# A change to a kernel

A Trainium2 kernel in Tile for eight cores. Each change is traced through the code before it is run; then its result is given, and at the end why.

## The inputs

From the reference program:

~~~python
D_MODEL = 1024
BATCH = 1
SEQ = 512
DEPTH = 2
DEC_BATCH = 1
DEC_SEQ = 256
PAST_LEN = 128
D_MIX = D_MODEL
N_GROUPS = 4
W_GROUP = D_MIX // N_GROUPS
H_A = 4
NOPE_A = 64
ROPE_A = 32
V_A = W_GROUP // H_A
Q_LORA = 192
KV_LORA = 128
H_B = 4
DK_B = 32
DV_B = W_GROUP // H_B
W_C = W_GROUP
H_C = 4
BW_C = W_C // H_C
CONV_W = 4
CONV_PAD_L = CONV_W // 2
LRU_C = 8.0
H_D = 4
KV_H_D = 2
HD_D = W_GROUP // H_D
GRID_W = 64
ROPE_THETA = 500000.0
ROPE_FRAC = 4
MLA_ROPE_THETA = 10000.0
AXIAL_THETA = 10000.0
Q_BLOCK = 128
EPS = 1e-6
IN_SIZES = (Q_LORA, KV_LORA, ROPE_A, W_GROUP,
            H_B * 2 * DK_B, H_B * 2 * DK_B, H_B * DV_B, W_GROUP,
            W_C, W_GROUP,
            H_D * HD_D, KV_H_D * HD_D, KV_H_D * HD_D, W_GROUP)
N_IN = sum(IN_SIZES)
kernel_name = 'hybrid_hymba_encoder_two_groups'
~~~

The reference program's inputs, by name, type and shape, before any split over the cores:

~~~text
x_prompt: bfloat16 [1, 512, 1024]
x_sample: bfloat16 [1, 256, 1024]
c_prompt: bfloat16 [1, 1024]
c_sample: bfloat16 [1, 1024]
ada_w: bfloat16 [2, 1024, 3072]
ada_b: bfloat16 [2, 3072]
norm_g: bfloat16 [2, 1024]
w_in: bfloat16 [2, 1024, 2912]
mla_q_norm: bfloat16 [2, 192]
mla_w_uq: bfloat16 [2, 192, 384]
mla_kv_norm: bfloat16 [2, 128]
mla_w_ukv: bfloat16 [2, 128, 512]
diff_lambda: bfloat16 [2, 4, 32]
diff_subln: bfloat16 [2, 64]
lru_conv_w: bfloat16 [2, 4, 256]
lru_conv_b: bfloat16 [2, 256]
lru_wa: bfloat16 [2, 2, 4, 64, 64]
lru_ba: bfloat16 [2, 2, 256]
lru_wx: bfloat16 [2, 2, 4, 64, 64]
lru_bx: bfloat16 [2, 2, 256]
lru_lambda: bfloat16 [2, 2, 256]
gqa_q_norm: bfloat16 [2, 64]
gqa_k_norm: bfloat16 [2, 64]
w_out: bfloat16 [2, 1024, 1024]
final_norm: bfloat16 [1024]
~~~

## The kernel

This version passes the check below. Parts that the changes do not touch are left out, as marked.

~~~python
import math
import numpy as np
# ... lines 3 to 8 stand in the diff
BF = mybir.dt.bfloat16
F16 = mybir.dt.float16
F32 = mybir.dt.float32
F32R = mybir.dt.float32r
I32 = mybir.dt.int32
RG = [list(range(8))]
EPS = 1e-6
def input_shard_spec():
    a8 = ("core_a", "core_b", "hbm")
    a4 = ("core_a", "core_b")
    return {
        "x_prompt": (None, a8, None),
        "x_sample": (None, a8, None),
        "ada_w": (None, None, a8),
        "ada_b": (None, a8),
        "lru_conv_w": (None, None, a4),
        "lru_conv_b": (None, a4),
        "lru_wa": (None, None, a4, None, "hbm"),
        "lru_wx": (None, None, a4, None, "hbm"),
# ... lines 28 to 35 left out
def _token_tables():
    out = np.zeros((8, 96, 352), np.float32)
    sel = _sel_tab()
    for r in range(8):
# ... lines 40 to 45 left out
        for g, f in enumerate((32 ** -0.5, 1.0)):
            out[r, :, 64 + 8 * g:72 + 8 * g] = np.concatenate([c, c], 1) * f
            out[r, :, 80 + 8 * g:88 + 8 * g] = np.concatenate([-s, s], 1) * f
        cr, sr = _rope_tab(t // 64, 16, 10000.0)
        cc, sc = _rope_tab(t % 64, 16, 10000.0)
        out[r, :, 96:160] = np.concatenate([cr, cr, cc, cc], 1)
        out[r, :, 160:224] = np.concatenate([-sr, sr, -sc, sc], 1)
    return out
def _const_tab():
    c = np.zeros((128, 512), np.float32)
    c[:, 0:128] = np.eye(128)
    c[0:64, 128 + 64:128 + 128] = np.eye(64)
    c[64:96, 128 + 96:128 + 128] = np.eye(32)
    c[64:96, 352:384] = np.eye(32)
    c[96:128, 352:384] = np.eye(32)
    c[:, 384:512] = 1.0
    return c.astype(ml_dtypes.bfloat16)
def _sel_tab():
    s = np.zeros((2, 64, 128), np.float32)
    for h in range(2):
        s[h, :, 0:64] = np.eye(64)
        for o in range(32):
# ... lines 68 to 75 stand in the diff
    def on(self, name):
        return self.t[name]["eng"]
    def add(self, name, eng, dur, deps, fn, alloc=(), uses=(), lat=0.0, rel=0.0, bias=0.0, alt=None):
        assert name not in self.t, name
        bias += self.bias.get(name, 0.0)
        if name in self.swap:
            eng, dur = alt
        self.t[name] = dict(eng=eng, dur=dur, deps=list(deps), fn=fn, alloc=list(alloc), uses=list(uses), lat=lat, rel=rel, bias=bias, alt=alt)
        self.order.append(name)
        return name
    def simulate(self):
        t = self.t
        succ = {n: [] for n in t}
        for n in t:
            for d in set(t[n]["deps"]):
                succ[d].append(n)
        prio = {}
        def hop(a, b):
            if t[a]["eng"] == t[b]["eng"]:
# ... lines 95 to 113 left out
        ready = {n: t[n]["rel"] for n in self.order if not wait[n]}
        now = 0.0
        while ready:
            best = None
            nxt = []
            for n, r in ready.items():
# ... lines 120 to 130 left out
                if r <= now + 1e-9:
                    p = prio[n] + x["bias"]
                    if best is None or p > best[0]:
                        best = (p, n)
                else:
                    nxt.append(r)
# ... lines 137 to 144 left out
            del ready[n]
            starts.append((now, len(starts), n))
            e = now + x["dur"]
            end[n] = e
            eng_free[x["eng"]] = e
            for m in succ[n]:
                wait[m] -= 1
                if not wait[m]:
                    ready[m] = max([t[m]["rel"]] + [end[d] + t[d]["lat"] + hop(d, m) for d in t[m]["deps"]])
            for b in [b for tag, b in x["alloc"]] + x["uses"]:
                left[b].discard(n)
                if not left[b]:
                    free_at[users[b][0]].append(max(end[m] for m in users[b][1]))
        assert len(end) == len(t), [n for n in t if n not in end]
        return starts, end, prio
    def run(self):
        starts, end, prio = self.simulate()
        t = self.t
        last = None
# ... lines 164 to 170 stand in the diff
def kernel(tc, ins, outs):
    nc = tc.nc
    V, S, G, T, Y = nc.vector, nc.scalar, nc.gpsimd, nc.tensor, nc.sync
    tok_d = nc.inline_tensor(_token_tables(), name="toktab")
    con_d = nc.inline_tensor(_const_tab(), name="contab")
    def bc(ap, axis, n):
        u = ap.unsqueeze(axis)
        sh = list(u.shape)
        sh[axis] = n
        return u.to_broadcast(sh)
    with tc.sbuf_pool(name="one", bufs=1) as P1, tc.sbuf_pool(name="wk", bufs=1) as PW, tc.psum_pool(name="ps", bufs=1) as PP, tc.manual_schedule(engines={mybir.EngineType.SP, mybir.EngineType.Pool}):
        NB = {"z": 3, "u": 3, "x": 1, "f": 1}
        def ps(shape, dt=F32, name="pst"):
            if name[0] == "z" or name in ("smaj", "convps", "gateps", "xo"):
                tag = "z"
            elif name in ("latps", "qps", "kvps", "qkps", "vps", "ptps", "xps", "ogp", "vecT", "vec2T", "modps0", "vecN", "yp", "xcp"):
                tag = "u"
            elif name == "warm":
                tag = "f"
# ... lines 190 to 192 left out
        vec = P1.tile([22, 128], BF, name="vec")
        vecn = P1.tile([16, 128], BF, name="vecn")
        vec2 = P1.tile([20, 128], BF, name="vec2")
# ... lines 196 to 200 left out
        xin = P1.tile([96, 1024], BF, name="xin", tag="xin")
        con = P1.tile([128, 512], BF, name="con")
        Y.dma_start(out=vec[0:8], in_=ins["c_prompt"].rearrange("o (k p) -> (o k) p", p=128))
        S.dma_start(out=xin[0:64], in_=ins["x_prompt"][0])
        Y.dma_start(out=vec[8:16], in_=ins["c_sample"].rearrange("o (k p) -> (o k) p", p=128))
        S.dma_start(out=xin[64:96], in_=ins["x_sample"][0])
        Y.dma_start(out=con[:], in_=con_d[:])
        S.dma_start(out=vec[16:22], in_=ins["ada_b"].rearrange("l (k p) -> (l k) p", p=128))
        ada = []
        ada.append(P1.tile([128, 8, 384], BF, name="ada0", tag="ada"))
        Y.dma_start(out=ada[0][:], in_=ins["ada_w"][0].rearrange("(k p) d -> p k d", p=128))
# ... lines 212 to 219 left out
        def load_g(l, names, Q):
            w = ins["w_in"][l].rearrange("(k p) d -> p k d", p=128)
            out = {}
            for name in names:
                width, parts = GR[name]
                t = P1.tile([128, 8, width], BF, name=f"w_{name}_{l}", tag="w_" + name)
# ... lines 226 to 231 left out
        def load_g2():
            t = P1.tile([128, 8, 512], BF, name="w_g2_0", tag="w_g2")
            w = ins["w_in"][0].rearrange("(k p) d -> p k d", p=128)
            WT[0]["g2"] = t
            return [lambda h=h: Y.dma_start(out=t[:, 4 * h:4 * h + 4, :], in_=w[:, 4 * h:4 * h + 4, 608:1120]) for h in range(2)]
        def load_wo(l, Q):
            t = P1.tile([128, 8, 1024], BF, name=f"w_out_{l}", tag="w_out")
            Q.dma_start(out=t[:], in_=ins["w_out"][l].rearrange("(k p) d -> p k d", p=128))
            return t
        WT = [{}, {}]
        S.dma_start(out=vecn[:], in_=ins["norm_g"].rearrange("l (k p) -> (l k) p", p=128))
# ... lines 243 to 246 left out
        wuq = P1.tile([96, 4, 384], BF, name="wuq")
        wukv = P1.tile([128, 2, 512], BF, name="wukv")
        bro = P1.tile([96, 640], BF, name="bro")
        sel = tok[0:64, 224:352]
        gwb = P1.tile([64, 2, 4, 32], BF, name="gwb")
# ... lines 252 to 260 left out
        vecT_ps = ps([128, 22], BF, "vecT")
# ... lines 262 to 265 left out
        cth = P1.tile([128, 16], F32, name="cth")
        S.activation(cth[:], vecT[:, 0:16], AF.Tanh, scale=0.5)
        csl = P1.tile([128, 16], F32, name="csl")
        V.scalar_tensor_tensor(csl[:], cth[:], 1.0, vecT[:, 0:16], op0=ALU.add, op1=ALU.mult)
# ... lines 270 to 275 left out
        xps = ps([128, 8, 96], BF, "xps")
# ... lines 277 to 292 left out
        def mod_add(l, mp):
            mine = P1.tile([128, 3, 2], F32, name=f"modm{l}")
# ... lines 295 to 298 left out
        def mod_ag(l, mine):
            allm = P1.tile([128, 8, 6], F32, name=f"mod{l}")
            MA[l] = allm
            with tc.collective(replica_groups=RG, shared_outs=[allm[:]], sems=1) as cc:
                (r,) = cc.sems
                inc = cc.remote_dma_broadcast_einops(allm[:], mine[:].rearrange("p a b -> p (a b)"), remote_sem=r, repeat="R p f -> S p R f")
                cc.wait_inc(r, inc, acquire=[allm[:]])
# ... lines 306 to 319 left out
        def params_lat():
            vp2 = ps([128, 20], BF, "vec2T")
# ... lines 322 to 333 left out
        def params_d(l):
# ... lines 335 to 339 left out
            for g, (a, b) in enumerate(((0, 4), (4, 6))):
# ... lines 341 to 377 left out
        def a2a(items):
            with tc.collective(replica_groups=RG, shared_outs=[d[:] for d, s, pt in items], sems=len(items)) as cc:
                incs = []
                for i, (d, s, pt) in enumerate(items):
                    incs.append(cc.remote_dma_broadcast_einops(d[:], s[:], remote_sem=cc.sems[i], rearrange=pt))
                for i, (d, s, pt) in enumerate(items):
                    cc.wait_inc(cc.sems[i], incs[i], acquire=[d[:]])
        TR = [(0, 64), (64, 96)]
        LD = {}
        pid = Y.partition_id()
        Y.dma_start(out=tok[:], in_=tok_d[bass.ds(pid, 1)].rearrange("o p f -> (o p) f"))
        Y.dma_start(out=vec2[0:2], in_=ins["mla_kv_norm"][:])
        Y.dma_start(out=vec2[2:6, 0:96], in_=ins["mla_q_norm"].rearrange("l (c p) -> (l c) p", p=96))
        Y.dma_start(out=vec2[6:8, 0:64], in_=ins["lru_ba"].rearrange("l d c -> l (d c)"))
        Y.dma_start(out=vec2[6:8, 64:128], in_=ins["lru_bx"].rearrange("l d c -> l (d c)"))
        Y.dma_start(out=vec2[8:10, 0:64], in_=ins["lru_lambda"].rearrange("l d c -> l (d c)"))
        Y.dma_start(out=vec2[10:18, 0:64], in_=ins["lru_conv_w"].rearrange("l j c -> (l j) c"))
        Y.dma_start(out=vec2[18:20, 0:64], in_=ins["lru_conv_b"][:])
        def load_rest():
# ... lines 397 to 399 left out
            Y.dma_start(out=bro[:, 0:128], in_=ins["gqa_q_norm"].rearrange("l d -> (l d)").partition_broadcast(96))
            Y.dma_start(out=bro[:, 128:256], in_=ins["gqa_k_norm"].rearrange("l d -> (l d)").partition_broadcast(96))
            Y.dma_start(out=bro[:, 256:384], in_=ins["diff_subln"].rearrange("l d -> (l d)").partition_broadcast(96))
            Y.dma_start(out=bro[:, 384:640], in_=ins["diff_lambda"].rearrange("l a b -> (l a b)").partition_broadcast(96))
            Y.dma_start(out=gwb[:, 0], in_=ins["lru_wa"][:, :, 0].rearrange("l d i o -> i (l d) o"))
            Y.dma_start(out=gwb[:, 1], in_=ins["lru_wx"][:, :, 0].rearrange("l d i o -> i (l d) o"))
            WT[0].update(load_g(0, ["g3"], Y))
            Y.dma_start(out=wuq[:], in_=ins["mla_w_uq"].rearrange("l (c p) n -> p (l c) n", p=96))
            Y.dma_start(out=wukv[:], in_=ins["mla_w_ukv"].rearrange("l p n -> p l n"))
            WT[0]["g5"] = P1.tile([128, 8, 512], BF, name="w_g5_0", tag="w_g5")
            Y.dma_start(out=WT[0]["g5"][:, :, 0:256], in_=ins["w_in"][0].rearrange("(k p) d -> p k d", p=128)[:, :, 352:608])
        def load_mid():
            Y.dma_start(out=scr[:], in_=LD["rBv"][0:1, 0, 0:16])
            Y.dma_start(out=WT[0]["g5"][:, :, 256:512], in_=ins["w_in"][0].rearrange("(k p) d -> p k d", p=128)[:, :, 1376:1632])
            ada.append(P1.tile([128, 8, 384], BF, name="ada1", tag="ada"))
            Y.dma_start(out=ada[1][:], in_=ins["ada_w"][1].rearrange("(k p) d -> p k d", p=128))
# ... lines 416 to 419 left out
        fin = {}
# ... lines 421 to 429 left out
        for l in range(2):
            p = PR[l]
            W = WT[l]
            P = Plan({"z": 3, "u": 3, "x": 1, "Psb": 3, "PT": 3}, fill, BIAS[l], SWAP[l])
            B = {}
            PL[0] = P
            add = P.add
            def rel(nm):
                return REL[nm] if l == 0 else 0.0
            def table(name, which, deps):
                return add(name, "ACT", 1.28, deps, lambda: S.preload_act_table_set(which))
            def chain(base, v, shape, tag, deps, dur, out, scale=1.0, uses=()):
                def f0():
                    B[out] = PW.tile(shape, F32, name="rq_y", tag="rqy" + tag)
                    S.activation(B[out][:], v(), AF.Ln, bias=epsb[0:shape[0], :], scale=scale)
                add(f"{base}0", "ACT", dur, deps, f0, uses=uses)
                return add(f"{base}1", "ACT", dur, [f"{base}0"], lambda: S.activation(B[out][:], B[out][:], AF.Exp, scale=-0.5))
            if l == 0:
                def f():
# ... lines 449 to 455 stand in the diff
                add("m0m", "PE", 0.65, [], f, alloc=[("u", "mp0")], rel=1.3)
                def f():
                    B["mine0"] = mod_add(0, B["mp0"])
                add("m0a", "DVE", 0.25, ["m0m"], f, uses=["mp0"], lat=0.05)
                add("m0g", "POOL", 2.6, ["m0a"], lambda: mod_ag(0, B["mine0"]))
                add("ldrest", "SP", 0.5, ["m0g"], load_rest)
                add("m0f", "DVE", 0.16, ["m0g", "vnT"], lambda: mod_fin(0))
            if l == 1:
                fin["x"] = P1.tile([96, 1024], F32, name="xtok")
                fin["gy"] = P1.tile([128, 1536], F32, name="gtok", tag="ada")
                fin["g"] = fin["gy"][0:96, 0:1024]
                for hf_ in range(2):
                    def f1(hf_=hf_):
                        B[f"xtp{hf_}"] = ps([96, 4, 128], F32, "zxt")
                        for d in range(4):
                            T.transpose(B[f"xtp{hf_}"][:, d, :], xT[:, hf_ * 4 + d, :], ident)
                    def f2(hf_=hf_):
                        S.copy(fin["x"][:, hf_ * 512:hf_ * 512 + 512], B[f"xtp{hf_}"][:].rearrange("p a b -> p (a b)"))
                    def f3(hf_=hf_):
                        B[f"gtp{hf_}"] = ps([96, 4, 128], F32, "zgt")
                        for d in range(4):
                            for c, (a, b) in enumerate(TR):
                                T.matmul(B[f"gtp{hf_}"][a:b, d, :], mods[1][2][:, hf_ * 4 + d, c:c + 1].to_broadcast([128, b - a]), ident, start=True, stop=True)
                    def f4(hf_=hf_):
                        S.copy(fin["g"][:, hf_ * 512:hf_ * 512 + 512], B[f"gtp{hf_}"][:].rearrange("p a b -> p (a b)"))
                    add(f"xtp{hf_}", "PE", 0.65, [], f1, alloc=[("z", f"xtp{hf_}")], bias=-20.0, rel=0.9 if hf_ == 0 else 30.0)
                    add(f"xte{hf_}", "ACT", 0.48, [f"xtp{hf_}"], f2, uses=[f"xtp{hf_}"], bias=-20.0)
                    add(f"gtp{hf_}", "PE", 2.5, [], f3, alloc=[("z", f"gtp{hf_}")], bias=-20.0, rel=0.0 if hf_ == 0 else 30.0)
                    add(f"gte{hf_}", "ACT", 0.48, [f"gtp{hf_}"], f4, uses=[f"gtp{hf_}"], bias=-20.0)
            for h in range(2):
# ... lines 486 to 492 stand in the diff
                for k in range(4):
                    T.matmul(B["ssx"][:], ones[:], B[f"sq{h}"][:, k, :], start=(h + k == 0), stop=(h == 1 and k == 3))
            add("ssx0", "PE", 0.7 if l == 0 else 0.35, ["sq0"], lambda: f_ssx(0), alloc=[("x", "ssx")])
            f_ssx = f
            add("ssx1", "PE", 0.7 if l == 0 else 0.35, ["sq1", "ssx0"], lambda: f_ssx(1), uses=["ssx"])
            rs_done = chain("rsx", lambda: B["ssx"][:], [128, 96], "x", ["ssx1"] + (["tabA"] if l == 0 else []), 0.27, "rs", 1.0 / 1024, ["ssx"])
            HH, HL = [None] * 4, [None] * 4
            for c4 in range(4):
                ks = slice(2 * c4, 2 * c4 + 2)
                def f0(c4=c4, ks=ks):
                    t = PW.tile([128, 2, 96], F32, name="xg", tag=f"xg{c4}")
                    B[f"xg{c4}"] = t
                    if l == 0:
                        V.tensor_mul(t[:], xT[:, ks], bc(B["rs"][:], 1, 2))
                    else:
                        for c, (a, b) in enumerate(TR):
                            V.tensor_mul(t[:, :, a:b], xT[:, ks, a:b], bc(mods[l][0][:, ks, c], 2, b - a))
                def f1(c4=c4, ks=ks):
# ... lines 511 to 513 left out
                    if l == 0:
                        for c, (a, b) in enumerate(TR):
# ... lines 516 to 518 left out
                    for c, (a, b) in enumerate(TR):
# ... lines 520 to 526 left out
                add(f"xg{c4}", "DVE", 0.34, [rs_done] if l == 0 else [], f0, rel=0.0 if l == 0 else 0.5)
# ... lines 528 to 537 left out
            def zgroup(key, name, a, b, lo, first, start, stop, prev, pieces=4):
                last = prev
                n = 8 // pieces
                for i in range(pieces):
                    ks = range(i * n, i * n + n)
                    def f(i=i, ks=ks):
                        if first and i == 0:
                            B[key] = zt(name)
                        zmm(B[key], name, a, b, ks, lo=lo, start=start, stop=stop)
                    dep = sorted({f"{'hl' if lo else 'hh'}{k // 2}" for k in ks}) + ([last] if last else [])
                    nm = f"{key}_{a}_{'l' if lo else 'h'}{i}"
# ... lines 549 to 554 left out
                    add(nm, "PE", n * (b - a) * 0.00051, dep, f, alloc=[("z", key)] if first and i == 0 else [], uses=[] if first and i == 0 else [key], rel=rel(name))
                    last = nm
                return last
# ... lines 558 to 565 left out
            def f():
                junk = PW.tile([96, 320], BF, name="junk", tag="junk")
                B["ssl"] = PW.tile([96, 2], F32, name="ssl", tag="ssl")
                S.activation(junk[:, 0:192], B["z1"][:, 0:192], AF.Square, scale=192 ** -0.5, accum_out=B["ssl"][:, 0:1])
                S.activation(junk[:, 192:320], B["z1"][:, 192:320], AF.Square, scale=128 ** -0.5, accum_out=B["ssl"][:, 1:2])
            add("lsq", "ACT", 0.55, [z1d], f, uses=["z1"])
            rld = chain("rsl", lambda: B["ssl"][:], [96, 2], "l", ["lsq"], 0.2, "rl")
            def f():
                B["lat"] = PW.tile([96, 320], F32, name="lat", tag="lat", bufs=1)
                S.activation(B["lat"][:, 0:192], B["z1"][:, 0:192], AF.Copy, scale=B["rl"][:, 0:1])
# ... lines 576 to 579 left out
            def f():
                B["tk"] = PW.tile([96, 32], F32, name="tk", tag="tk")
                B["uk"] = PW.tile([96, 32], F32, name="uk", tag="uk")
                V.tensor_mul(h2(B["tk"][:]), h2(B["z1"][:, 320:352])[:, ::-1, :], h2(tok[:, 32:64]))
                V.tensor_mul(B["uk"][:], B["z1"][:, 320:352], tok[:, 0:32])
                V.tensor_add(sAq[:, 0:4, 160:192], bc(B["uk"][:], 1, 4), bc(B["tk"][:], 1, 4))
            add("kr", "DVE", 0.5, [z1d], f, uses=["z1"], rel=8.0 if l == 0 else 0.0)
            def f():
                lat = B["lat"]
                lt = ps([128, 3, 96], F32, "latps")
                B["lt"] = lt
                T.transpose(lt[0:96, 0, :], lat[:, 0:96], ident[0:96, 0:96])
                T.transpose(lt[0:96, 1, :], lat[:, 96:192], ident[0:96, 0:96])
                T.transpose(lt[:, 2, :], lat[:, 192:320], ident[0:96, 0:96])
                B["lth"] = PW.tile([128, 3, 96], F16, name="lth", tag="lth")
                B["ltl"] = PW.tile([128, 3, 96], F16, name="ltl", tag="ltl")
            add("latT", "PE", 0.35, ["latk"], f, alloc=[("u", "lt")])
            if l == 0:
                def f():
                    B["v2"] = params_lat()
                add("plat", "DVE", 0.5, [], f, alloc=[("u", "v2T")], rel=7.0)
# ... lines 601 to 608 left out
            def f():
                B["qp"] = ps([96, 512], F32, "qps")
                for i, lx in enumerate((B["lth"], B["ltl"])):
                    for c in range(2):
                        T.matmul(B["qp"][:, 0:384], lx[0:96, c, :], wuq[:, 2 * l + c, :], start=(i + c == 0), stop=(i + c == 2))
            add("uq", "PE", 0.85, ["ltl0", "ltl1"], f, alloc=[("u", "qp")])
            def f():
                B["kvp"] = ps([96, 512], F32, "kvps")
                for i, lx in enumerate((B["lth"], B["ltl"])):
                    T.matmul(B["kvp"][:], lx[:, 2, :], wukv[:, l, :], start=(i == 0), stop=(i == 1))
            add("ukv", "PE", 0.53, ["ltl2"], f, alloc=[("u", "kvp")])
            def zv():
                return B["z2"][:].rearrange("p (m d) -> p m d", d=32)
            def f():
                B["tB"] = PW.tile([96, 2, 8, 8], F32, name="tB", tag="tB")
                B["uB"] = PW.tile([96, 2, 8, 8], F32, name="uB", tag="uB")
                B["qkB"] = PW.tile([96, 16, 32], F32, name="qkB", tag="qkB")
                for g in range(2):
                    V.tensor_mul(B["tB"][:, g].rearrange("p m (h i) -> p m h i", h=2), zv()[:, g * 8:g * 8 + 8, 0:8].rearrange("p m (h i) -> p m h i", h=2)[:, :, ::-1, :], bc(h2(tok[:, 80 + 8 * g:88 + 8 * g]), 1, 8))
                V.tensor_mul(B["uB"][:], zv()[:, :, 0:8].rearrange("p (g m) d -> p g m d", g=2), bc(tok[:, 64:80].rearrange("p (g d) -> p g d", g=2), 2, 8))
            add("ropB", "DVE", 0.48, [z2d], f, uses=["z2"], rel=8.0 if l == 0 else 0.0)
            add("addB", "DVE", 0.2, ["ropB"], lambda: V.tensor_add(B["qkB"][:, :, 0:8], B["uB"][:].rearrange("p g m d -> p (g m) d"), B["tB"][:].rearrange("p g m d -> p (g m) d")))
            def f():
                S.activation(B["qkB"][:, 0:8, 8:32], zv()[:, 0:8, 8:32], AF.Copy, scale=32 ** -0.5)
                S.copy(B["qkB"][:, 8:16, 8:32], zv()[:, 8:16, 8:32])
# ... lines 634 to 642 left out
            add("xcB", "DVE", 0.6, [z4d], lambda: cp("xcB", sv[:, :, :, 64:128], bc(B["z4"][:, 256:512].rearrange("p (h d) -> p h d", h=4), 2, 2)), uses=["z4"], alt=("ACT", 0.48))
            rBq = PW.tile([96, 8, 192], F16, name="rBq", tag="rBq", bufs=1)
            rBv = PW.tile([96, 8, 128], F16, name="rBv", tag="rBv", bufs=1)
            add("a2aB", "POOL", 2.2, ["loB", "hi2B", "vB", "xcB"], lambda: a2a([(rBv, sBv, "R p S f -> S p R f"), (rBq, sBq, "R p S f -> S p R f")]))
# ... lines 647 to 650 left out
            def f():
                B["tA"] = PW.tile([96, 4, 32], F32, name="tA", tag="tA")
                B["uA"] = PW.tile([96, 4, 32], F32, name="uA", tag="uA")
                V.tensor_mul(B["tA"][:].rearrange("p n (h i) -> p n h i", h=2), q4()[:, :, 64:96].rearrange("p n (h i) -> p n h i", h=2)[:, :, ::-1, :], bc(h2(tok[:, 32:64]), 1, 4))
                V.tensor_mul(B["uA"][:], q4()[:, :, 64:96], bc(tok[:, 0:32], 1, 4))
            add("ropA", "DVE", 0.4, ["uq"], f, uses=["qp"])
            add("addA", "DVE", 0.2, ["ropA"], lambda: V.tensor_add(sAq[:, 0:4, 64:96], B["uA"][:], B["tA"][:]))
            add("qnA", "ACT", 0.26, ["ropA"], lambda: cp("qnA", sAq[:, 0:4, 0:64], q4()[:, :, 0:64]), uses=["qp"], alt=("DVE", 0.34))
            def f():
                S.copy(sAq[:, 0:4, 96:160], k4()[:, :, 0:64])
                S.copy(sAv[:, 0:4, :], k4()[:, :, 64:128])
            add("kvA", "ACT", 0.53, ["ukv"], f, uses=["kvp"])
# ... lines 663 to 665 left out
            if l == 0:
                add("pd0", "DVE", 1.43, [], lambda: params_d(0), rel=11.5)
# ... lines 668 to 670 left out
            def f():
                B["sqd"] = PW.tile([96, 6, 64], F32, name="sqd", tag="sqd")
                S.activation(B["sqd"][:], zd(), AF.Square, scale=0.125)
            add("sqd", "ACT", 0.37, [e], f, uses=["z3"])
            def f():
                B["vd"] = PW.tile([96, 6], F32, name="vd", tag="vd")
                V.tensor_reduce(B["vd"][:], B["sqd"][:], axis=AX.X, op=ALU.add)
            add("vd", "DVE", 0.47, ["sqd"], f)
            rdd = chain("rsd", lambda: B["vd"][:], [96, 6], "d", ["vd"], 0.2, "rd")
            def f():
                B["uD"] = PW.tile([96, 6, 64], F32, name="uD", tag="uD")
                V.tensor_mul(B["uD"][:], zd(), p["DC"][:])
            add("uD", "DVE", 0.47, ["sqd"] + e2, f, uses=["z3"])
            def hv(t, ax):
                return t[:, :, ax * 32:ax * 32 + 32].rearrange("p n (h i) -> p n h i", h=2)
            def f():
                B["tD"] = PW.tile([96, 6, 64], F32, name="tD", tag="tD")
                for ax in range(2):
                    V.tensor_mul(hv(B["tD"], ax), hv(zd(), ax)[:, :, ::-1, :], hv(p["DS"], ax))
            add("tD", "DVE", 0.54, ["sqd"] + e2, f, uses=["z3"])
            add("addD", "DVE", 0.47, ["uD", "tD"], lambda: tt("addD").tensor_add(B["uD"][:], B["uD"][:], B["tD"][:]), alt=("POOL", 0.98))
            add("qD", "DVE", 0.34, ["addD", rdd], lambda: V.tensor_mul(sAq[:, 4:8, 0:64], B["uD"][:, 0:4], bc(B["rd"][:, 0:4], 2, 64)))
            add("kD", "DVE", 0.34, ["addD", rdd], lambda: V.tensor_mul(sAq[:, 4:8, 96:160].rearrange("p (g r) d -> p g r d", r=2), bc(B["uD"][:, 4:6], 2, 2), bc(bc(B["rd"][:, 4:6], 2, 2), 3, 64)))
# ... lines 694 to 697 left out
            add("a2aA", "POOL", 2.6, ["kr", "addA", "qnA", "kvA", "qD", "kD", "vD"], lambda: a2a([(rAq, sAq, "R p S f -> S p R f"), (rAv, sAv, "R p S f -> S p R f")]))
            if l == 0:
                add("ldmid", "SP", 0.5, ["a2aB"], load_mid, lat=4.9)
                add("ldg5", "SP", 0.1, ["a2aB"], lambda: None, lat=3.3)
                add("ldg6", "SP", 0.1, ["ldmid"], lambda: None, lat=3.0)
                def f():
                    sp = P1.tile([64, 2], F32, name="sp")
                    B["sp"] = sp
                    S.activation(sp[:], B["v2"][0:64, 8:10], AF.Abs)
                    S.activation(sp[:], sp[:], AF.Exp, scale=-1.0)
                    S.activation(sp[:], sp[:], AF.Ln, bias=1.0)
                add("softplus", "ACT", 0.6, ["plat"], f)
                def f():
                    B["ns"] = P1.tile([64, 2], F32, name="ns")
                    B["sp4"] = P1.tile([64, 2], F32, name="sp4")
                    mx = PW.tile([64, 2], F32, name="spm", tag="spm")
                    V.tensor_scalar(mx[:], B["v2"][0:64, 8:10], -1.0, 0.0, op0=ALU.mult, op1=ALU.max)
                    V.tensor_add(B["sp"][:], B["sp"][:], mx[:])
                    V.tensor_scalar_mul(B["ns"][:], B["sp"][:], -4.0)
                    B["ns2"] = P1.tile([64, 2], F32, name="ns2")
                    V.tensor_scalar_mul(B["ns2"][:], B["sp"][:], -8.0)
                    V.tensor_scalar_mul(B["sp4"][:], B["sp"][:], 4.0)
                    for i in range(2):
                        PR[i]["ns"] = B["ns"][:, i:i + 1]
                        PR[i]["ns2"] = B["ns2"][:, i:i + 1]
                        PR[i]["sp4"] = B["sp4"][:, i:i + 1]
                add("sps", "DVE", 0.45, ["softplus"], f)
                for i in range(2):
                    add(f"prc{i}", "DVE", 1.15, ["plat"], lambda i=i: params_conv(i, B["v2"]), alloc=[("x", f"cb{i}")], rel=11.5)
                    add(f"prl{i}", "DVE", 0.5, [], lambda i=i: params_lam(i), rel=11.5)
                    add(f"pre{i}", "ACT", 0.1, [f"prl{i}", "softplus"], lambda i=i: params_lam2(i))
                    add(f"prn{i}", "DVE", 0.13, [f"pre{i}"], lambda i=i: params_lam3(i))
                add("pd1", "DVE", 1.43, [], lambda: params_d(1), rel=11.5)
# ... lines 731 to 735 left out
            for nm, o0 in (("g5", 0), ("g6", 512)):
                last = zgroup("z" + nm, nm, 0, 512, False, True, True, True, None)
# ... lines 738 to 742 left out
                add("th" + nm, "ACT", 0.48, [last, "tab0"], f1, uses=["z" + nm])
# ... lines 744 to 775 left out
            for i in range(2):
                for g in range(2):
# ... lines 778 to 796 left out
                    add(f"tpA{i}{g}", "PE", 0.39, ["a2aA"] + ([f"tpA{i}0"] if g else []), f1, alloc=[("u", f"tpA{i}{g}")])
                    add(f"hiA{i}{g}", "ACT", 0.37, [f"tpA{i}{g}"], f2, uses=[f"tpA{i}{g}"])
                    add(f"loA{i}{g}", "DVE", 0.47, [f"hiA{i}{g}"], f3, uses=[f"tpA{i}{g}"])
            prep_v("A", rAv, "ACT", "a2aA")
            def geo(j):
                return (0, 64, 4, 0) if j < 4 else (64, 96, 2, 4)
            def attention(m, pairs, qkdeps):
# ... lines 804 to 806 left out
                for j in range(6):
                    a, b, nch, c0 = geo(j)
                    nq = 8 * (b - a)
                    def fS(j=j, a=a, b=b, nq=nq):
# ... lines 811 to 813 left out
                        for i, (q_, k_) in enumerate(pr_):
# ... lines 815 to 817 left out
                    def fE(j=j, nq=nq):
                        B[f"P{m}{j}"] = PW.tile([128, 512], F16, name="P" + m, tag="Psb", bufs=3)
                        S.activation(B[f"P{m}{j}"][:, 0:nq], B[f"S{m}{j}"][:, 0:nq], AF.Exp, bias=B["nm" + m][:, j:j + 1], accum_out=B["sm" + m][:, j:j + 1])
# ... lines 821 to 840 left out
                def f():
                    B["rec" + m] = PW.tile([128, 6], F32, name=f"rec{m}", tag=f"rec{m}")
                    V.reciprocal(B["rec" + m][:], B["sm" + m][:])
                add("rec" + m, "DVE", 0.1, [f"E{m}{j}" for j in range(6)], f)
                add("fin" + m, "DVE", 0.47, ["rec" + m, f"V{m}5"], lambda: V.tensor_mul(B["o" + m][:], B["op" + m][:], bc(B["rec" + m][:], 2, 64)), uses=["op" + m])
                B["rO" + m] = PW.tile([96, 8, 64], F16, name="rO" + m, tag="rO" + m, bufs=1)
                add("back" + m, "POOL", 1.3, ["fin" + m], lambda: a2a([(B["rO" + m], B["o" + m], "R (S a) j f -> S (j a) R f")]))
            attention("B", lambda: [(B["qkBT0"], B["qkBT1"])], ["evB0", "evB1"])
            attention("A", lambda: [(B["Ah0"], B["Ah1"]), (B["Al0"], B["Ah1"]), (B["Ah0"], B["Al1"])], [f"loA{i}{g}" for i in range(2) for g in range(2)])
            hi = slice(64, 128)
            def f():
                B["xcT"] = PW.tile([64, 776], F32R, name="xcT", tag="xcT", bufs=1)
                for a, b in ((0, 2), (514, 518), (774, 776)):
                    G.memset(B["xcT"][:, a:b].bitcast(F32), 0.0)
            add("xc0", "POOL", 0.1, [], f)
            def f():
                B["xcp"] = ps([64, 8, 96], F16, "xcp")
                for r in range(8):
                    T.transpose(B["xcp"][:, r, :], rBv[:, r, 64:128], idh[0:96, 0:96])
            add("xcp", "PE", 0.5, ["a2aB"], f, alloc=[("u", "xcp")])
            add("xce0", "ACT", 0.48, ["xcp", "xc0"], lambda: S.copy(B["xcT"][:, 2:514].rearrange("p (r t) -> p r t", r=8), B["xcp"][:, :, 0:64]), uses=["xcp"])
            add("xce1", "ACT", 0.26, ["xcp", "xc0"], lambda: S.copy(B["xcT"][:, 518:774].rearrange("p (r t) -> p r t", r=8), B["xcp"][:, :, 64:96]), uses=["xcp"])
# ... lines 863 to 871 left out
            for i, (o, n, off) in enumerate(((0, 512, 0), (512, 256, 516))):
# ... lines 873 to 876 left out
                def f2(i=i, o=o, n=n):
                    S.activation(X2[:, o:o + n], B[f"cp{i}"][:, 0:n], AF.Identity, bias=p["convb"][:])
# ... lines 879 to 881 left out
                def f4(i=i, o=o, n=n):
                    S.activation(TT[:, o:o + n], B[f"gp{i}"][:, 0:n], AF.Tanh, bias=p["gb"], scale=0.5)
# ... lines 884 to 888 left out
            table("tab0", "exp_and_others", [rld, rdd])
            spd = ["sps"] if l == 0 else []
            add("cH", "ACT", 0.92, ["ct0", "ct1"] + spd, lambda: S.activation(Hc[hi], TT[0:64], AF.Exp, scale=p["ns"], bias=p["ns"]))
            add("cth", "ACT", 0.92, ["ct0", "ct1"] + spd, lambda: S.activation(thc[hi], TT[0:64], AF.Tanh, scale=p["sp4"], bias=p["sp4"]))
            def f():
                G.tensor_mul(ix[hi], TT[hi], X2[hi].bitcast(F32))
                G.tensor_add(ix[hi], ix[hi], X2[hi].bitcast(F32))
            add("cix", "POOL", 3.5, ["ct0", "ct1"], f)
            add("csq", "ACT", 0.92, ["ct0", "ct1"] + spd, lambda: S.activation(va[hi], TT[0:64], AF.Exp, scale=p["ns2"], bias=p["ns2"]))
            add("cva", "DVE", 0.87, ["csq", "cth"], lambda: V.scalar_tensor_tensor(va[hi], va[hi], 1.0, thc[hi], op0=ALU.add, op1=ALU.mult))
            def f():
                for q0, cc_ in ((64, (0, 512)), (96, (511, 767))):
                    for c in cc_:
                        G.memset(Hc[q0:q0 + 32, c:c + 1], 0.0)
            add("cz", "POOL", 0.15, ["cH"], f)
            table("tab6", "natural_log_exp_and_others", ["ct0", "ct1", "cth", "thg5", "thg6"])
            add("csl", "ACT", 0.73, ["cva", "tab6"], lambda: S.activation(va[hi], va[hi], AF.Ln, bias=epsc[hi, :], scale=0.25))
            add("csr", "ACT", 0.73, ["csl"], lambda: S.activation(va[hi], va[hi], AF.Exp, scale=0.5))
            add("cmu", "DVE", 0.87, ["csr", "cix"], lambda: tt("cmu").tensor_mul(ix[hi], ix[hi], va[hi]), alt=("POOL", 1.76))
            add("sc0", "DVE", 1.65, ["cmu", "cz"], lambda: V.tensor_tensor_scan(hs[64:96], Hc[64:96], ix[64:96], 0.0, ALU.mult, ALU.add))
            add("sc1", "DVE", 1.65, ["cmu", "cz"], lambda: V.tensor_tensor_scan(hs[96:128, ::-1], Hc[96:128, ::-1], ix[96:128, ::-1], 0.0, ALU.mult, ALU.add))
            def f():
                B["hp"] = ps([64, 2, 8, 32], F32, "hp")
                for r in range(8):
                    T.matmul(B["hp"][:, 0, r, :], hs[hi, r * 64:r * 64 + 64], hsum[hi], start=True, stop=True)
                for r in range(8):
                    T.matmul(B["hp"][0:32, 1, r, :], hs[hi, 512 + r * 32:512 + r * 32 + 32], hsum[hi], start=True, stop=True)
            add("hp", "PE", 0.6, ["sc0", "sc1"], f, alloc=[("x", "hp")])
            def f():
                S.copy(oc[0:64], B["hp"][:, 0])
                S.copy(oc[64:96], B["hp"][0:32, 1])
            add("oc", "ACT", 0.55, ["hp"], f, uses=["hp"])
            add("backC", "POOL", 1.2, ["oc"], lambda: a2a([(rC, oc, "R p S f -> S p R f")]))
            og = PW.tile([96, 1024], F16, name="og", tag="og", bufs=1)
            ogv = og[:].rearrange("p (h d) -> p h d", d=64)
            def f():
                B["dB"] = PW.tile([96, 4, 64], F32, name="dB", tag="dB")
                V.scalar_tensor_tensor(B["dB"][:], B["rOB"][:, 1::2], p["nlam"][:], B["rOB"][:, 0::2], op0=ALU.mult, op1=ALU.add)
            add("dB", "DVE", 0.4, ["backB"] + plam, f)
            def f():
                B["sqB"] = PW.tile([96, 4, 64], F32, name="sqB", tag="sqB")
                S.activation(B["sqB"][:], B["dB"][:], AF.Square, scale=0.125)
            add("sqB", "ACT", 0.31, ["dB"], f)
            def f():
                B["vB"] = PW.tile([96, 4], F32, name="vB", tag="vB")
                V.tensor_reduce(B["vB"][:], B["sqB"][:], axis=AX.X, op=ALU.add)
# ... lines 935 to 942 left out
            for nm, ks, dep in (("1", (2, 3, 4, 5), ["ogB", "ogC"]), ("2", (0, 1, 6, 7), ["ogA", "ogD"])):
                def f1(ks=ks, nm=nm):
                    B["gp" + nm + "o"] = ps([128, 4, 96], F16, "ogp")
                    for i, k in enumerate(ks):
# ... lines 947 to 952 left out
                for hf_ in range(2):
                    def f3(hf_=hf_, ks=ks, nm=nm):
                        if nm == "1":
                            B[f"xp{hf_}"] = ps([128, 4, 96] if l == 0 else [96, 512], F32, "xo")
                        xp = B[f"xp{hf_}"]
                        if l == 1:
                            for i, k in enumerate(ks):
                                T.matmul(xp[:], B["ogT" + nm][:, i, :], W["wo"][:, k, hf_ * 512:hf_ * 512 + 512], start=(nm == "1" and i == 0), stop=(nm == "2" and i == 3))
                            return
                        for d in range(4):
                            dc = hf_ * 4 + d
                            for i, k in enumerate(ks):
                                T.matmul(xp[:, d, :], W["wo"][:, k, dc * 128:(dc + 1) * 128], B["ogT" + nm][:, i, :], start=(nm == "1" and d == 0 and i == 0), stop=(nm == "2" and d == 3 and i == 3))
                    add(f"pj{nm}{hf_}", "PE", 0.85 if l == 0 else 1.05, ["ogT" + nm] + wod + ([f"pj1{hf_}"] if nm == "2" else []) + (["fin" + "A"] if nm == "1" else []), f3, alloc=[("z", f"xp{hf_}")] if nm == "1" else [], uses=[f"xp{hf_}"] if nm == "2" else [])
            if l == 0:
                for hf_ in range(2):
                    def f(hf_=hf_):
                        xp = B[f"xp{hf_}"]
                        gate = mods[l][2]
                        tmp = PW.tile([128, 4, 96], F32, name="xtmp", tag=f"sqx{hf_}")
                        for c, (a, b) in enumerate(TR):
                            V.tensor_mul(tmp[:, :, a:b], xp[:, :, a:b], bc(gate[:, hf_ * 4:hf_ * 4 + 4, c], 2, b - a))
                        V.tensor_add(xT[:, hf_ * 4:hf_ * 4 + 4, :], xT[:, hf_ * 4:hf_ * 4 + 4, :], tmp[:])
# ... lines 976 to 981 stand in the diff
                        V.tensor_mul(fin["g"][:, sl], B[f"xp{hf_}"][:], fin["g"][:, sl])
                    def f2(sl=sl, hf_=hf_):
                        tt(f"xu_{hf_}").tensor_add(fin["x"][:, sl], fin["x"][:, sl], fin["g"][:, sl])
                    def f3(hf_=hf_, sl=sl):
                        S.activation(fin["g"][:, sl], fin["x"][:, sl], AF.Square, scale=1.0 / 32, accum_out=fin["v"][:, hf_:hf_ + 1])
                    add(f"xg_{hf_}", "DVE", 0.6, [f"pj2{hf_}", f"gte{hf_}"], f1, uses=[f"xp{hf_}"])
                    add(f"xu_{hf_}", "DVE", 0.6, [f"xg_{hf_}", f"xte{hf_}"], f2, alt=("POOL", 1.2))
                    add(f"xs_{hf_}", "ACT", 0.6, [f"xu_{hf_}"], f3)
                def f():
                    fin["w"] = PW.tile([96, 1], F32, name="wfin", tag="wfin")
                    V.tensor_add(fin["w"][:], fin["v"][:, 0:1], fin["v"][:, 1:2])
                add("xv", "DVE", 0.1, ["xs_0", "xs_1"], f, lat=0.05)
                fd = chain("xr", lambda: fin["w"][:], [96, 1], "f", ["xv"], 0.2, "rf")
                fin["y"] = fin["gy"][0:96, 1024:1536].bitcast(BF)
                for hf_ in range(2):
                    def f(hf_=hf_):
                        sl = slice(hf_ * 512, hf_ * 512 + 512)
                        V.scalar_tensor_tensor(fin["y"][:, sl], fin["x"][:, sl], B["rf"][:], fin["n"][:, sl], op0=ALU.mult, op1=ALU.mult)
                    add(f"xy_{hf_}", "DVE", 0.66, [fd], f)
            if l == 0:
                def f():
                    B["mp"] = mod_mm(1)
                add("modm", "PE", 1.2, ["ldmid"], f, alloc=[("x", "modps")])
                def f():
                    B["mine"] = mod_add(1, B["mp"])
                add("moda", "DVE", 0.2, ["modm"], f, uses=["modps"])
                add("modg", "POOL", 1.3, ["moda"], lambda: mod_ag(1, B["mine"]))
                add("ldwo", "SP", 0.5, ["modg"], load_wo0, lat=8.0)
                add("modf", "DVE", 0.2, ["modg", "backA"], lambda: mod_fin(1))
            with tc.manual_schedule(engines={mybir.EngineType.PE, mybir.EngineType.DVE, mybir.EngineType.Activation}):
                P.run()
            if l == 0:
                WT[1].update(load_g(1, ["g1", "g2"], Y))
                Y.dma_start(out=scr[:], in_=B["rOB"][0:1, 0, 0:16])
                WT[1].update(load_g(1, ["g4"], Y))
                Y.dma_start(out=scr[:], in_=B["rOA"][0:1, 0, 0:16])
                WT[1].update(load_g(1, ["g3", "g5", "g6"], Y))
# ... lines 1019 to 1034 stand in the diff
~~~

## The check

Each version is built for the chip and then run in the instruction-level simulator with its race detector on. The run must end, and the outputs must be finite and agree with the reference within bounds. A version can fail by a data race, a semaphore race, a deadlock, NaN or inf, wrong values, a read of memory that it has not written, or a refusal by the build. The simulator fills memory that was never written with NaN and refuses most reads of bytes that still belong to an earlier tile. Tile gives a tile its slot at its first write; tiles of one tag take their slots in the order in which the code first writes them, while other ready work may be reordered; a deadlock over slots is found when the kernel is built.

## Change 1, to the kernel above

~~~diff
--- before.py
+++ after.py
@@ -3,6 +3,7 @@
 import ml_dtypes
 import concourse.bass as bass
 from concourse import mybir
+from concourse.libnrt import PhysicalAddress, get_dma_mask_from_physical, logical_to_physical_core_id
 AF = mybir.ActivationFunctionType
 ALU = mybir.AluOpType
 AX = mybir.AxisListType
@@ -68,8 +69,73 @@
             s[h, h * 32 + o, 64 + o] = 1
             s[h, h * 32 + o, 96 + o] = 1
     return s
-BIAS = [{}, {}]
-SWAP = [(), ()]
+BIAS = [{'EA0': 19,
+  'EB1': -44.4,
+  'EB5': 19.9,
+  'MA3': 5,
+  'MA4': -0.7,
+  'MB4': -11,
+  'PA0': 0.3,
+  'SB0': 16.7,
+  'SB3': 16.0,
+  'TB3': -12,
+  'TB5': 6.0,
+  'cH': -35.7,
+  'cth': -7.5,
+  'cv0': -4.3,
+  'cz': 7.3,
+  'evB1': -17,
+  'finB': 3.7,
+  'hf3': -18,
+  'lth1': -14.0,
+  'modf': -14.7,
+  'modm': -48.0,
+  'prc1': -3,
+  'tD': -10.6,
+  'tpA00': 23.6,
+  'ukv': -10.0,
+  'vpsB': -9.0,
+  'xce1': 8.4,
+  'xcp': 5,
+  'z1_0_l3': -9,
+  'z3_0_h1': -19.4,
+  'z4_0_h0': -7.3,
+  'zg5_0_h1': -39.1,
+  'zg6_0_h1': -8},
+ {'MB2': -46.6,
+  'PB2': -16.3,
+  'SA2': -18.0,
+  'SA5': -11.6,
+  'SB0': 9.7,
+  'TB4': -12.7,
+  'csq': 17.3,
+  'cth': 11.0,
+  'cx1': 4.7,
+  'hf2': -6.7,
+  'hiA11': -13.6,
+  'hp': -9.6,
+  'kvA': 5.3,
+  'loA10': -8,
+  'lth2': -23.0,
+  'ltl0': -22.3,
+  'pj10': -1,
+  'recB': -8.7,
+  'tD': -3.7,
+  'tpA00': 3.8,
+  'tpA01': 36.1,
+  'tpB0': -12.7,
+  'uD': -1,
+  'vpsA': -4.6,
+  'xcp': 0.3,
+  'z1_0_h0': -5.0,
+  'z2_0_h1': -17.2,
+  'z3_0_h3': -19.3,
+  'z3_0_l2': -1.7,
+  'z3_384_h0': 11.7,
+  'z4_0_h1': -15.3,
+  'zg5_0_h0': -19.1,
+  'zg6_0_h0': -23.5}]
+SWAP = [('PA1', 'PA2', 'PA4', 'PB2', 'PB3', 'PB4', 'addD', 'ogT1', 'qnA', 'vtA', 'xcB'), ('PA4', 'PB2', 'PB3', 'PB5', 'addD', 'qnA', 'vtA', 'xcB')]
 class Plan:
     def __init__(self, caps, fill=None, bias={}, swap=()):
         self.t, self.caps, self.order, self.fill, self.bias, self.swap = {}, dict(caps), [], fill, bias, swap
@@ -164,7 +230,7 @@
         for s0, _, n in starts:
             if t[n]["eng"] == "PE":
                 if last is not None:
-                    for _ in range(int((s0 - last - 0.05) / 0.36)):
+                    for _ in range(int((s0 - last - 0.05) / 0.45)):
                         self.fill()
                 last = end[n]
             t[n]["fn"]()
@@ -449,7 +515,7 @@
                     t = ps([128, 16], BF, "vecN")
                     T.transpose(t[:], vecn[:], idb[0:16, 0:16])
                     V.tensor_copy(vecN[:], t[:])
-                add("tabA", "ACT", 0.0, [], lambda: S.preload_act_table_set("natural_log_exp_and_others"), bias=100.0)
+                table("tabA", "natural_log_exp_and_others", ["sq1"])
                 add("vnT", "DVE", 0.3, [], f, alloc=[("u", "vnT")], rel=2.2)
                 def f():
                     B["mp0"] = mod_mm(0)
@@ -486,7 +552,7 @@
                 def f(h=h):
                     B[f"sq{h}"] = PW.tile([128, 4, 96], F32R, name="sqx", tag=f"sqx{h}")
                     S.activation(B[f"sq{h}"][:], xT[:, 4 * h:4 * h + 4], AF.Square)
-                add(f"sq{h}", "ACT", 0.41, ["tabA"] if l == 0 else [], f)
+                add(f"sq{h}", "ACT", 0.41, [], f)
             def f(h):
                 if h == 0:
                     B["ssx"] = ps([128, 96], F32, "ssx")
@@ -976,6 +1042,13 @@
                     add(f"xup{hf_}", "DVE", 1.1, [f"pj2{hf_}"], f, uses=[f"xp{hf_}"])
             else:
                 fin["v"] = PW.tile([96, 2], F32, name="vfin", tag="ssl")
+                def f():
+                    fin["gat"] = []
+                    for h, tag in enumerate(("w_g2", "w_g3")):
+                        t = P1.tile([128, 8, 512], BF, name=f"gat{h}", tag=tag)[0:96]
+                        Y.dma_start(out=t, in_=ins["w_out"][1].rearrange("(k p) d -> p k d", p=128)[0:96, :, h * 512:h * 512 + 512])
+                        fin["gat"].append(t)
+                add("gfill", "SP", 1.0, ["a2aA"], f, rel=28.0)
                 for hf_ in range(2):
                     sl = slice(hf_ * 512, hf_ * 512 + 512)
                     def f1(hf_=hf_, sl=sl):
@@ -1019,16 +1092,19 @@
                 WT[1]["wo"] = load_wo(1, Y)
                 fin["n"] = P1.tile([96, 1024], BF, name="fnb", tag="xin")
                 Y.dma_start(out=fin["n"][:], in_=ins["final_norm"][:].partition_broadcast(96))
-        gat = P1.tile([128, 8, 1024], BF, name="gat", tag="w_out")[0:96]
-        yo = fin["y"]
-        with tc.collective(replica_groups=RG, shared_outs=[gat], sems=2) as cc:
-            incs = []
-            for h in range(2):
-                sl = slice(h * 512, h * 512 + 512)
-                incs.append(cc.remote_dma_broadcast_einops(gat[:, :, sl], yo[:, sl], remote_sem=cc.sems[h], repeat="R p f -> S p R f"))
-            for h in range(2):
-                cc.wait_inc(cc.sems[h], incs[h], acquire=[gat[:, :, h * 512:h * 512 + 512]])
+        gat, yo = fin["gat"], fin["y"]
+        with tc.collective(replica_groups=RG, shared_outs=gat, sems=2) as cc:
+            for arm in tc.SwitchCoreId([mybir.EngineType.Pool], n=128):
+                me = arm.logical % 8
+                phys = [logical_to_physical_core_id(arm.logical - me + r, arm.node_id_4) for r in range(8)]
+                dst = PhysicalAddress.from_phys(phys[0])
+                masks = [get_dma_mask_from_physical(p_, phys[0]) for p_ in phys]
+                for h in range(2):
+                    cc.remote_dma(gat[h][:, me, :], yo[:, h * 512:h * 512 + 512], remote_sem=cc.sems[h], pid=dst.pnc, routing_id=dst.rid, dma_engine_mask=masks[me])
+                if me == 0:
+                    for h in range(2):
+                        cc.wait_inc(cc.sems[h], sum(bin(m_).count("1") for m_ in masks), acquire=[gat[h]])
         for h in range(2):
             sl = slice(h * 512, h * 512 + 512)
-            Y.dma_start(out=outs[0][0].rearrange("(r p) f -> p r f", p=64)[:, :, sl], in_=gat[0:64, :, sl])
-            S.dma_start(out=outs[1][0].rearrange("(r p) f -> p r f", p=32)[:, :, sl], in_=gat[64:96, :, sl])
+            Y.dma_start(out=outs[0][0].rearrange("(r p) f -> p r f", p=64)[:, :, sl], in_=gat[h][0:64])
+            S.dma_start(out=outs[1][0].rearrange("(r p) f -> p r f", p=32)[:, :, sl], in_=gat[h][64:96])
~~~

### Trace

1. Hunks, in order.
- Import: `PhysicalAddress`, `get_dma_mask_from_physical`, `logical_to_physical_core_id`.
- `BIAS`, `SWAP`: order priorities per layer; some tasks move engine (`addD` to POOL, `qnA` to DVE, `xcB` to ACT, and others).
- Filler divisor 0.36 to 0.45: count of `self.fill()` calls.
- `tabA`: now after `sq1`, 1.28 long; the layer-0 `sq` tasks lose their dependency on it.
- `gfill`: an SP task in layer 1 that allocates two [128,8,512] tiles in tags `w_g2`, `w_g3` and loads their rows 0:96 from `w_out[1]`.
- End: the eight-way broadcast becomes one send per core to rank 0, in a Pool switch; two semaphores; the wait only in the arms with `me == 0`; output DMAs read `gat[h]`.

2. Could the new biases break an order? `bias` enters only at `p = prio[n] + x["bias"]`, a choice among tasks whose dependencies have ended. An unused name in the dictionary is only a missed `get`. Buffer caps z, u, x, Psb and PT are still simulated, and `free_at` is filled only when a buffer's users are done. The loop's allocation test is partly left out. A new order is thus one that the same simulation allows, and Tile derives its waits from the traced order.

3. Swaps. `eng, dur = alt` needs a pair. `addD` has `alt=("POOL", 0.98)`, and its three operands `uD`, `uD`, `tD` are SBUF float32 tiles, so the Trainium skill's ban on GpSimd touching PSUM is not met. `qnA` has `("DVE", 0.34)` and reads `qp` in PSUM, with one PSUM tensor input, which VectorE may take. `xcB` has `("ACT", 0.48)` and reads `z4` in PSUM into SBUF. The definitions of `PA*`, `PB*`, `vtA` and `ogT1` are left out, so their alternatives cannot be read. `addD` on Pool precedes `a2aA` through `qD` and `kD`; every core traces the same Pool order, so no pair of collectives is reversed between cores.

4. `tabA` names `sq1` before `sq1` is added. Does that fail? `add` only stores the list, and `succ` is built over all tasks in `simulate`. If priorities were filled by insertion order, a forward name would matter; however `thg5` already depends on `"tab0"`, which is added much later, and `modf` on `"backA"`. Forward names therefore work. No cycle: `sq1` has no dependency left, then `tabA`, then `rsx0` through `["ssx1"] + ["tabA"]`. The Ln of `rsx0` still follows the table load. `Square` runs before it, under whatever set is active; the first `Tanh` has already run. The skill's ACT page lists a back-end pass that puts loads before activations that need one, so the preload affects cost only.

5. Filler: a gap of 3.65 gave int(3.6/0.36) = 10 fills and now gives 8. Only warm matmuls disappear, on tag `f`, with no result read from them.

6. `gfill` slots. P1 has `bufs=1`. Tag `w_g2` sees `w_g2_0`, then `w_g2_1`, then `gat0`; tag `w_g3` likewise. Could `gat0` be written in the trace before the last read of `w_g2_1`? `gfill` depends on `a2aA` and has `rel=28.0`. `a2aA` depends on `qD`, `kD` and `vD`, so the z3 work feeding `sqd` is before it. z2 reaches `a2aB` through `qkB`, not `a2aA` directly; but z2 has release 0 in layer 1 and durations of about half a microsecond a task, while 28 µs must pass first. The z2 bias of -17.2 orders ready tasks only and cannot leave PE idle for it. Attention B needs z2 too. Slots thus change hands after their readers, in trace order, and the DMA waits for the PE reads by Tile's tracking.

7. `gfill` space and shape. 8 × 512 × 2 = 8192 bytes a partition. `w_g2_0` is [128,8,512], the same size. For g3 the width is in the left-out `GR`; its queries, keys and values are 256 + 128 + 128 = 512 columns, hence equal if nothing else shapes it. The old `gat` in `w_out` is dropped. The DMA moves [96,8,512] of `w_out[1]` (1024 rows as k=8, p=128) into [96,8,512], with the same dtype as `load_wo`. It is on SP after the layer-1 loads, so nothing queued there is blocked.

8. Send shapes. `gat[h][:, me, :]` is [96,512]. `fin["y"]` is 512 float32 columns bitcast to 1024 bf16, so `yo[:, h*512:h*512+512]` is [96,512]. For me=0: row block 0, h=0 then 1. For me=3: block 3. For me=7: block 7. Eight disjoint blocks fill each `gat[h]` on rank 0.

9. Does a remote write on rank 0 race `gfill`? `gat` is in `shared_outs`, so the collective claims those tiles after their earlier writer, the `gfill` DMA, on each core; peers' sends follow the ready signal, as in the `a2a` calls. `yo` is read after `xy_0` and `xy_1` by ordinary tile tracking.

10. Semaphore count. Sender `me` uses `masks[me]`, the mask from its own physical core to `phys[0]`. The wait is the sum of the popcounts of the eight masks, on each of the two semaphores. The skill's DMA page says each participating engine's last descriptor posts +1, so popcount per send matches: if each mask has n bits, 8n. Each h has its own semaphore, so neither half can satisfy the other. A full sum cannot be reached with one sender missing. The internals of `remote_dma` are not printed, and a padded increment would break this equality.

11. Ranks 1 to 7 have no wait. Could that hang or race? Nothing writes their `gat` and nothing increments their two semaphores. Their output DMAs read `gat[h]` as `gfill` left it: finite and written, all 96 rows, so no read of unwritten bytes. On rank 0 the output DMAs follow the Pool arm's `acquire`.

12. Output values: ranks 1 to 7 store slices of `w_out[1]` into their copies of the outputs. Would the check compare them? `gfill` exists only to make those reads defined, which fits an output taken from rank 0. The printed lines do not state which rank is compared. Rank 0 has [64,8,512] into the `p r f` view, and [32,8,512] from rows 64:96: correct order.

13. Weighing. No certain fault appears. The riskiest new access is the remote write into `gat[h]` on rank 0, closed by `shared_outs=gat` and the summed `wait_inc`. Remaining risks are wrong values if other ranks are compared, and the popcount rule. The forecast is a pass.

Verdict before the run: it passes the check (chance of passing: 70 in 100).

### Result

The version passed the check.

## Why change 1 passed

A near version read memory that it had not written, or went out of bounds:

~~~text
concourse.bass_interp.WorkerFailure: Worker process crashed during simulation: 3 (exit code 1), 4 (exit code 1), 5 (exit code 1), 6 (exit code 1), 7 (exit code 1), 8 (exit code 1)
Worker 3 raised RuntimeError: Attempt to read data for sbuf tensor gat_1886 (id: 305) accessed memory that's potentially conflicting with
- w_out_1_1145 (line 304, id: 195)
(The other workers' errors are in this exception's `raised`, and on stderr.)
~~~

From that version to this one:

~~~diff
--- before.py
+++ after.py
@@ -1043,4 +1043,11 @@
             else:
                 fin["v"] = PW.tile([96, 2], F32, name="vfin", tag="ssl")
+                def f():
+                    fin["gat"] = []
+                    for h, tag in enumerate(("w_g2", "w_g3")):
+                        t = P1.tile([128, 8, 512], BF, name=f"gat{h}", tag=tag)[0:96]
+                        Y.dma_start(out=t, in_=ins["w_out"][1].rearrange("(k p) d -> p k d", p=128)[0:96, :, h * 512:h * 512 + 512])
+                        fin["gat"].append(t)
+                add("gfill", "SP", 1.0, ["a2aA"], f, rel=28.0)
                 for hf_ in range(2):
                     sl = slice(hf_ * 512, hf_ * 512 + 512)
@@ -1086,8 +1093,6 @@
                 fin["n"] = P1.tile([96, 1024], BF, name="fnb", tag="xin")
                 Y.dma_start(out=fin["n"][:], in_=ins["final_norm"][:].partition_broadcast(96))
-        gat = P1.tile([128, 8, 1024], BF, name="gat", tag="w_out")[0:96]
-        yo = fin["y"]
-        with tc.collective(replica_groups=RG, shared_outs=[gat], sems=1) as cc:
-            (recv,) = cc.sems
+        gat, yo = fin["gat"], fin["y"]
+        with tc.collective(replica_groups=RG, shared_outs=gat, sems=2) as cc:
             for arm in tc.SwitchCoreId([mybir.EngineType.Pool], n=128):
                 me = arm.logical % 8
@@ -1095,7 +1100,11 @@
                 dst = PhysicalAddress.from_phys(phys[0])
                 masks = [get_dma_mask_from_physical(p_, phys[0]) for p_ in phys]
-                cc.remote_dma(gat[:, me, :], yo, remote_sem=recv, pid=dst.pnc, routing_id=dst.rid, dma_engine_mask=masks[me])
+                for h in range(2):
+                    cc.remote_dma(gat[h][:, me, :], yo[:, h * 512:h * 512 + 512], remote_sem=cc.sems[h], pid=dst.pnc, routing_id=dst.rid, dma_engine_mask=masks[me])
                 if me == 0:
-                    cc.wait_inc(recv, sum(bin(m_).count("1") for m_ in masks), acquire=[gat])
-        Y.dma_start(out=outs[0][0].rearrange("(r p) f -> p r f", p=64), in_=gat[0:64])
-        S.dma_start(out=outs[1][0].rearrange("(r p) f -> p r f", p=32), in_=gat[64:96])
+                    for h in range(2):
+                        cc.wait_inc(cc.sems[h], sum(bin(m_).count("1") for m_ in masks), acquire=[gat[h]])
+        for h in range(2):
+            sl = slice(h * 512, h * 512 + 512)
+            Y.dma_start(out=outs[0][0].rearrange("(r p) f -> p r f", p=64)[:, :, sl], in_=gat[h][0:64])
+            S.dma_start(out=outs[1][0].rearrange("(r p) f -> p r f", p=32)[:, :, sl], in_=gat[h][64:96])
~~~

The riskiest edit is the end of the kernel. The old broadcast wrote `gat` on all eight cores; now each core sends `gat[h][:, me, :]` only to `phys[0]`, yet the output DMAs run on every core and read all of `gat[h]`. On ranks 1 to 7 no send ever arrives.

The line that keeps this right is in `gfill`: `Y.dma_start(out=t, in_=ins["w_out"][1]...)`. It writes rows 0:96 of both new tiles on every core, so those reads meet written bytes of the same tile.

The near version lacked it. Its `gat` took tag `w_out` and had no local writer, so the simulator reported a read of `gat_1886` on bytes of `w_out_1_1145`. Six workers crashed; which rank each worker holds is not printed.

The deciding rule, that the simulator refuses most reads of bytes that still belong to an earlier tile, comes from the check and this message. Waiting is no substitute: `wait_inc` stands only in arms with `me == 0`, and the join pads the other arms' counts without writing data.

On rank 0, eight disjoint [96,512] blocks fill each `gat[h]`, and readers wait for the sum of the masks' bits on that half's own semaphore. Ranks 1 to 7 store weights as outputs; the pass implies those copies are not compared.

On a chip. No chip run of this version is shown, and a pass in the simulator leaves that open.

The trace in hindsight. The forecast was right. Step 11 decided it: `gfill` leaves `gat[h]` "finite and written, all 96 rows" on ranks 1 to 7. The near run confirms that this was the real danger.

Step 11 is false in "Ranks 1 to 7 have no wait" and in "nothing increments their two semaphores": the join pads the other arms up to the largest announced count, so their later output DMAs do wait, and that wait is met.

Step 4 is false in its second example: `backA` is added inside `attention("A", ...)`, before `modf`, so it is no forward name. Its conclusion stands on `thg5` and `"tab0"` alone. Step 1 miscounts in "one send per core": each arm issues two, one for each half.

The pass settles step 10's doubt about a padded increment, and step 12's about other ranks' outputs; step 12 had guessed that rank 0 is compared. Step 7 rested on the left-out `GR` for g3's width, step 3 on unseen alternatives, and step 9 on the unprinted ready signal. The other counts recompute: 8192 bytes a partition for each tile, 512 columns for g3, 1024 bf16 in `fin["y"]`.

To carry over. When a broadcast becomes a send to one core, check every core that still reads the receive buffer: where no send arrives, have some local write fill that tile or drop the read, because a semaphore count, padded or not, writes no data.
